# A change to a kernel

A Trainium2 kernel in raw Bass. Each change is traced through the code before it is run; then its result is given, and at the end why.

## The inputs

From the reference program:

~~~python
D_MODEL = 1024
BATCH = 1
SEQ = 1024
DEPTH = 1
DEC_BATCH = 8
DEC_SEQ = 16
PAST_LEN = 512
CHUNK = 64
QUERY_BLOCK = CHUNK
N_HEADS = 8
HEAD_DIM = 64
ATT_WIDTH = N_HEADS * HEAD_DIM
N_IDX_HEADS = 8
IDX_DIM = 64
MAX_TOPK = 256
D_RNN = D_MODEL
N_RNN_BLOCKS = 8
RNN_BLOCK = D_RNN // N_RNN_BLOCKS
CONV_WIDTH = 4
LRU_C = 8.0
N_GROUPS = 4
EXPERTS_PER_GROUP = 4
N_EXPERTS = N_GROUPS * EXPERTS_PER_GROUP
TOP_K_EXPERTS = 2
D_EXPERT = 256
ROPE_THETA = 10000.0
LN_EPS = 1e-5
DN_ALPHA = (2.0 * DEPTH) ** 0.25
DN_BETA = (8.0 * DEPTH) ** -0.25
SPLITS = (ATT_WIDTH, ATT_WIDTH, ATT_WIDTH, N_IDX_HEADS * IDX_DIM, IDX_DIM, N_IDX_HEADS,
          D_RNN, D_RNN, D_MODEL, D_MODEL)
D_IN_PROJ = int(sum(SPLITS))
SPLIT_POINTS = tuple(int(v) for v in np.cumsum(SPLITS)[:-1])
kernel_name = 'hybrid_dsa_rglru_hmoe_stream'
~~~

The reference program's inputs, by name, type and shape:

~~~text
x_prompt: float32 [1, 1024, 1024]
x_sample: float32 [8, 16, 1024]
cache_k: float32 [1, 8, 512, 8, 64]
cache_v: float32 [1, 8, 512, 8, 64]
cache_k_idx: float32 [1, 8, 512, 64]
state_conv: float32 [1, 8, 3, 1024]
state_h: float32 [1, 8, 1024]
w_in: float32 [1, 1024, 6216]
conv_w: float32 [1, 4, 1024]
conv_b: float32 [1, 1024]
w_rg_a: float32 [1, 8, 128, 128]
b_rg_a: float32 [1, 1024]
w_rg_x: float32 [1, 8, 128, 128]
b_rg_x: float32 [1, 1024]
lru_lambda: float32 [1, 1024]
w_branch_attn: float32 [1, 512, 1024]
w_branch_rnn: float32 [1, 1024, 1024]
w_out: float32 [1, 1024, 1024]
ln1_g: float32 [1, 1024]
ln1_b: float32 [1, 1024]
w_router_group: float32 [1, 1024, 4]
b_router_group: float32 [1, 4]
w_router_expert: float32 [1, 1024, 16]
b_router_expert: float32 [1, 16]
w_gate_up: float32 [1, 16, 1024, 512]
w_down: float32 [1, 16, 256, 1024]
ln2_g: float32 [1, 1024]
ln2_b: float32 [1, 1024]
~~~

## The kernel

This version passes the check below. Parts that the changes do not touch are left out, as marked.

~~~python
import numpy as np
import concourse.bass as bass
from concourse import mybir
D = 1024
KB = D // 128
PROMPT, BATCH_S, SEQ_S, PAST = 1024, 8, 16, 512
TP = PROMPT // 128
TOK = PROMPT + BATCH_S * SEQ_S
TT = TOK // 128
H, HD = 8, 64
CHUNK = 64
LS = PAST + SEQ_S
LK = PAST + 128
NSEL_P, NSEL_S = 256, LS // 4
RB, RC = 3, TOK // 3
E, DE = 16, 256
MS = 192
MR = MS // 2
MT_MAX = TOK // MS
GB, DB = 3, 3
ALPHA = 2.0 ** 0.25
EPS = 1e-5
BIG = 1e30
COL = dict(q=0, k=512, v=1024, qi=1536, ki=2048, xr=2120, gr=3144, ga=4168, gb=5192)
ZIN = 6216
CHUNKS = [("qi", 1536, 256), ("qi", 1792, 256), ("kw", 2048, 72), ("q", 0, 256), ("q", 256, 256),
          ("k", 512, 256), ("k", 768, 256), ("v", 1024, 256), ("v", 1280, 256)]
NCH = len(CHUNKS)
NV = 40
def host_constants():
    half = HD // 2
    freqs = (np.float32(10000.0) ** (-np.arange(half, dtype=np.float32) / np.float32(half))).astype(np.float32)
    pos = np.concatenate([np.arange(PROMPT), PAST + np.tile(np.arange(SEQ_S), BATCH_S)]).astype(np.float32)
# ... lines 34 to 42 left out
    misc = np.concatenate([ident, same_q, of_batch, np.tile(prio[None], (128, 1)), eps], axis=1)
# ... lines 44 to 46 left out
def build(nc, I, O):
    f32, f32r, bf16, i32 = mybir.dt.float32, mybir.dt.float32r, mybir.dt.bfloat16, mybir.dt.int32
    ALU, ACT, AX = mybir.AluOpType, mybir.ActivationFunctionType, mybir.AxisListType
    def sb(name, shape, at, dt=f32):
        return nc.alloc_sbuf_tensor_at(name, shape, dt, offset=at)
    sem_names = {}
    def sem(name):
        sem_names[name] = nc.alloc_semaphore(name)
        return sem_names[name]
    def wait(eng, s, v):
        if not isinstance(v, int) or v > 0:
            eng.wait_ge(s, v)
    A0 = 16512
    at = [A0]
    def small(name, shape, dt=f32, size=4):
        n = size
        for s in shape[1:]:
            n *= s
        t = sb(name, shape, at[0], dt)
        at[0] += (n + 31) // 32 * 32
        return t
    ROPE = small("rope", [128, TT, 128])
    MISC = small("misc", [128, 128 + 128 + 8 + 20 + 1])
    IDB = small("ident_bf16", [128, 128], bf16, 2)
    RBM = small("same_query_of_batch_bf16", [128, BATCH_S, 128], bf16, 2)
    JUNK = sb("compare_out", [128, 1024], at[0] - 2048, bf16)
    VEC = small("channel_vectors", [128, KB, NV])
    HB = small("half_gate_biases", [128, KB, 2])
    SPV = small("lru_rate", [128, KB, 8])
    WI = small("index_head_weights", [128, TT, H])
    RBIAS = small("router_bias", [128, 20])
    THR = small("threshold_bits", [128, 7], i32)
    CAND = small("candidate_bits", [128, 7], i32)
    KEEP = small("kept_bits", [128, 7], i32)
    CNT = small("counts", [128, 7])
    MX = small("row_max", [128, 8 * H + BATCH_S])
    NMX = small("minus_row_max", [128, 8 * H + BATCH_S])
    SUMS = small("row_sum", [128, 8 * H + BATCH_S])
    RSUM = small("inverse_row_sum", [128, 8 * H + BATCH_S])
    RTT = small("rope_tmp", [128, 256])
    A1 = at[0]
    IDENT = MISC[:, 0:128]
    SAMEQ = MISC[:, 128:256]
    OFB = MISC[:, 256:264]
    PRIO = MISC[:, 264:284]
# ... lines 92 to 98 left out
    END = 229344
    XH = sb("x_hi", [128, KB, TOK], XHo, f32r)
    XL = sb("x_lo", [128, KB, TOK], XLo, f32r)
    XIN = sb("x_in", [128, 3, D], R2)
    QT = sb("q_T", [128, 4, TOK], R2)
    KT = sb("k_T", [128, 4, TOK], R2 + 18432)
    QIT = sb("qi_T", [128, 4, TOK], R3)
    V = sb("v", [128, TT, 512], R3)
    KIT = sb("ki_T", [128, TOK], R4)
    QDB = sb("q_sample_pairs", [128, BATCH_S, 4, 32], R4)
# ... lines 109 to 113 left out
    SC = sb("scores", [128, o + LK], R5)
    BDEC = sb("mask_sample_bf16", [128, LK], R5 + 4 * (o + LK), bf16)
    B01 = sb("mask_tiles_0_1", [128, 256], R5 + 4 * (o + LK) + 2 * LK)
    WRAW = sb("w_raw", [128, 2, 4, 256], R6)
    WH = sb("w_hi", [128, 2, KB, 256], R6 + 8192, f32r)
    WL = sb("w_lo", [128, 2, KB, 256], R6 + 8192 + 16384, f32r)
    Z = sb("z", [128, 2, 256], R6 + 40960)
    ROT = sb("roped", [128, 2, 256], R6 + 43008)
    assert R6 + 45056 <= END, (R6 + 45056, END)
    b = R2
    RL = sb("relu_dots", [128, 4, 512], b)
    QDI = sb("qi_sample", [64, BATCH_S, H, SEQ_S], b + 8192)
    WQ = sb("w_query", [128, BATCH_S, 128], b + 12288)
    KIC = sb("ki_cache", [128, 2, 4, 64], b + 16384)
    KDI = sb("ki_cache_T", [64, 2, 512], b + 18432)
    RLD = sb("relu_dots_sample", [128, LK], b + 22528)
    QSEL = sb("wi_spread", [128, 128], b + 32256)
    WCOL = sb("wi_column", [128, BATCH_S], b + 25088)
    VIN = sb("vectors_in", [128, D], b + 25600)
    VTMP = sb("vec_tmp", [128, 10, KB], b + 30720)
    OWN = sb("own_new_keys", [128, 2, 128], b + 31232)
    AH = sb("attn_hi", [128, 4, TOK], R6, f32r)
    AL = sb("attn_lo", [128, 4, TOK], R2, f32r)
    P = sb("p", [128, 2, 1024], R6 + 18432)
    PT = sb("p_T", [128, 2, 1024], R6 + 18432 + 8192)
    ON = sb("attn_out", [128, 2, 512], R6 + 18432 + 16384)
    KC = sb("k_cache", [128, 4, 512], R2 + 36864)
    VC = sb("v_cache", [128, 2, 4, 512], R6 + 18432)
    KTD = sb("k_cache_T", [128, 4, 512], R2 + 36864 + 8192 - 0)
    PD = sb("p_sample", [128, LK], R6 + 18432 + 16384)
    PTD = sb("p_sample_T", [128, 5, 128], R6 + 18432 + 16384 + 2560)
    assert R6 + 18432 + 16384 + 5120 <= END
    RING = END - 12288 - 32
    RRAW = sb("ring_raw", [128, 2, 4, 128], RING)
    RHI = sb("ring_hi", [128, 2, 4, 128], RING + 4096, f32r)
    RLO = sb("ring_lo", [128, 2, 4, 128], RING + 8192, f32r)
    MERG = sb("merged", [128, KB, TOK], R2 + 18432)
    SG = sb("sigmoid", [128, TOK], A0)
    M2 = R2 + 18432 + 36864
    RNN = sb("rnn", [128, KB, TOK], M2)
    RNL = sb("rnn_lo", [128, KB, TOK], M2, f32r)
    W0 = M2 + 36864
    XP = sb("conv_in", [128, 3 + PROMPT + BATCH_S * 19], W0)
    ACC = sb("conv_acc", [128, 3 + PROMPT + BATCH_S * 19], W0 + 4736)
    TI = sb("gate_i", [128, TOK], W0 + 2 * 4736)
    SQ = sb("a_squared", [128, TOK], W0 + 2 * 4736 + 4608)
    assert W0 + 2 * 4736 + 2 * 4608 <= RING, (W0 + 2 * 4736 + 2 * 4608, RING)
    WRG = sb("w_rg", [128, 2, 128], W0 + 2 * 4736 + 2 * 4608)
    OUTC = sb("conv_and_h_out", [128, KB, 36], A1 - 1152)
    OUTR = sb("conv_and_h_rows", [36, D], R2 + 4608)
    XC = sb("conv_out", [128, TOK], R2)
    TA = sb("gate_a", [128, TOK], R2 + 4608)
    AA = sb("decay", [128, TOK], R2 + 9216)
    HH = sb("hidden", [128, TOK], R2 + 13824)
    RNH0 = sb("rnn_hi_0", [128, 4, TOK], R2, f32r)
    RNH1 = sb("rnn_hi_1", [128, 4, TOK], W0, f32r)
    MH = sb("merged_hi", [128, KB, TOK], XHo, f32r)
    ML = sb("merged_lo", [128, KB, TOK], R2 + 18432, f32r)
    YACC = sb("y", [128, TT, D], XLo)
    MT = sb("mix_T", [128, TOK], R2)
    X1T = sb("x1_T", [128, KB, TOK], R2 + 18432)
    LGT = sb("logits_T", [20, TOK], R2 + 8704)
    LNP = sb("ln_params", [128, 4, D], M2)
    C0 = M2 + 16384
    RLG = sb("router", [128, KB, 20], C0)
    LG = sb("logits", [128, TT, 20], C0 + 640)
# ... lines 180 to 182 left out
    BEFORE = sb("earlier_tokens", [128, 128], A0)
    ONES = sb("ones", [128, 128], A0 + 512)
    ST = sb("ln_stats", [128, TT, 54], A0 + 1024)
    SLOTF = sb("slot_f32", [128, 2, TT], A0 + 2976)
    SLOT = sb("slot", [128, 2, TT], A0 + 3072, i32)
    EOFF = sb("expert_offset", [128, 2, E], A0 + 3168)
    NMAXF = sb("largest_expert_f32", [128, 1], A0 + 3296)
    NMAX = sb("largest_expert", [128, 1], A0 + 3328, i32)
    M3 = C0 + 9216
    WG = [sb(f"w_gate_up_{i}", [128, KB, 2 * DE], a) for i, a in enumerate((M3, XHo, XHo + 16384))]
    WD = [sb(f"w_down_{i}", [128, 2, D], M3 + 16384 + 8192 * i) for i in range(DB)]
    assert M3 + 16384 + 8192 * DB <= END
    XG = sb("expert_rows", [MR, 2, 2, D], R2)
    XGT = sb("expert_rows_T", [128, 2, KB, MS], R2 + 18432)
    YE = sb("expert_out", [MR, 2, 2, D], R2 + 30720)
    HE = sb("expert_hidden", [128, 2, 2, MS], R2 + 47104)
    SE = sb("expert_silu", [128, 2, 2, MS], R2 + 50176)
    assert R2 + 50176 + 3072 <= M2
    ZERO = sb("zeros", [MR, D], W0 + 2 * 4736 + 4608)
    YG = sb("gathered_expert_out", [128, 4, 2, D], XHo)
    XS = nc.dram_tensor("x1_by_expert", (E * TOK, D), f32, kind="Internal").ap()
    YS = nc.dram_tensor("y_by_expert", (E * TOK, D), f32, kind="Internal").ap()
    XS_1, YS_1 = [a[0:E * MS, :].rearrange("(e h p) d -> e p h d", e=E, h=2) for a in (XS, YS)]
    XS_N, YS_N = [a[E * MS:, :].rearrange("(e j h p) d -> e j p h d", e=E, j=MT_MAX - 1, h=2) for a in (XS, YS)]
    WG_D = I["w_gate_up"].rearrange("e (k p) n -> e p k n", p=128)
    WD_D = I["w_down"].rearrange("e (k p) n -> e p k n", p=128)
    PS = nc.alloc_psum_tensor("psum", [128, 8, 512], f32)
# ... lines 210 to 219 left out
    s_ddot = sem("ddot")
    s_dexp = sem("dexp")
    s_dmax = sem("dmax")
    s_dot = sem("dot")
# ... lines 224 to 235 left out
    s_kdi = sem("kdi")
# ... lines 237 to 274 left out
    s_setup = sem("setup")
    s_sp = sem("sp")
# ... lines 277 to 280 left out
    s_vc = [sem(f"vc{i}") for i in range(2)]
    s_vec = sem("vec")
    s_vout = sem("vout")
    s_vps = sem("vps")
    s_wcol = sem("wcol")
    s_wl = sem("wl")
    s_wraw = [sem(f"wraw{i}") for i in range(2)]
    s_wrg = sem("wrg")
    s_x1 = sem("x1")
    s_xc = sem("xc")
    s_xh = sem("x_hi_ready")
    s_xin = [sem(f"xin{i}") for i in range(3)]
    s_xl = sem("x_lo_ready")
# ... lines 294 to 297 left out
    s_za = sem("za")
    s_zev = sem("zev")
    s_zt = sem("zt")
    s_ztev = sem("ztev")
# ... lines 302 to 338 left out
    s_ost = sem("overflow_out_stored")
    def w_cols(w, k0, nk, c0):
        return w.rearrange("(k p) n -> p k n", p=128)[:, k0:k0 + nk, c0:c0 + 128]
    pieces = []
# ... lines 343 to 357 left out
    NPIECE = len(pieces)
# ... lines 359 to 368 left out
    def bank_of(i, c):
        return PS[:, 3 * (i % 2) + c, 0:RC]
    def storing(gi):
        return CHUNKS[gi // TT][0] in ("k", "kw")
    def stores_before(gi, parity):
        return len([x for x in range(gi) if storing(x) and x % 2 == parity])
    def turned(gi):
        return len([x for x in range(gi + 1) if CHUNKS[x // TT][0] != "v"])
    NG = TT * NCH
    NTURN = turned(NG - 1)
    B_GI = 3 * TT
    UNITS = [(t, k0, min(512, 128 * (t + 1) - k0)) for t in range(2, TP) for k0 in range(0, 128 * (t + 1), 512)]
    DOTS = [(t, k0, n, h) for (t, k0, n) in UNITS for h in range(H)]
    ND = len(DOTS)
    XT0 = 2 * TT
    reader = {"ga": "act", "ba": "dve", "xr": "act", "gr": "act", "gb": "act", "br": "dve", "mx": "act"}
    def piece_done(p):
        i = max(i for i, b in enumerate(blocks) if b[2] <= p)
        if p == blocks[i][2] + blocks[i][3] - 1:
            return s_set, 3 * (i + 1)
        return s_rused, len([1 for _, _, p0, n in blocks for q in range(p0, p0 + n - 1) if q <= p])
    def reads_until(i, eng):
        return len([b for b in blocks[:i + 1] if reader[b[0]] == eng])
    def mm3(out, ah, al, bh, bl, first, last):
        nc.tensor.matmul(out, ah, bh, start=first, stop=False)
        nc.tensor.matmul(out, al, bh, start=False, stop=False)
        return nc.tensor.matmul(out, ah, bl, start=False, stop=last)
    def wk(name):
        return I["w_in"].rearrange("(k p) n -> p k n", p=128)
    def x_rows(t):
        return I["x_prompt"][128 * t:128 * t + 128, :] if t < TP else I["x_sample"]
    def overflowing(eng):
        return eng.value_load(NMAX[0:1, 0:1], min_val=0, max_val=TOK) > MS
    def route(dve, v, link):
        def bc(x, n):
            return x.unsqueeze(2).broadcast_to([128, TT, n])
        def first_max(x, mx, tmp, tm, hot, prio, n):
            link(v.tensor_reduce(mx, x, AX.X, ALU.max))
            link(v.tensor_tensor(tmp, x, bc(mx, n), ALU.is_equal))
            link(v.tensor_tensor(tmp, tmp, prio.unsqueeze(1).broadcast_to([128, TT, n]), ALU.mult))
            link(v.tensor_reduce(tm, tmp, AX.X, ALU.max))
            link(v.tensor_tensor(hot, tmp, bc(tm, n), ALU.is_equal))
        lg, le = LG[:, :, 0:4], LG[:, :, 4:20]
        first_max(lg, G1[:, 0, :], G4[:, 3, :, :], G1[:, 1, :], G4[:, 0, :, :], PRIO[:, 16:20], 4)
        v.tensor_tensor(G4[:, 1, :, :], lg, bc(G1[:, 0, :], 4), ALU.subtract).then_inc(s_rdif, 1)
        dve.wait_ge(s_rtx, 1)
        link(v.tensor_reduce(G1[:, 2, :], G4[:, 2, :, :], AX.X, ALU.add))
# ... lines 416 to 424 left out
        first_max(lm, G1[:, 8, :], G16[:, 3, :, :], G1[:, 7, :], G16[:, 4, :, :], PRIO[:, 0:16], 16)
        v.tensor_tensor(G1[:, 4, :], G1[:, 8, :], G1[:, 6, :], ALU.subtract).then_inc(s_rdif, 1)
        dve.wait_ge(s_rtx, 2)
        link(v.tensor_scalar(G1[:, 9, :], G1[:, 5, :], 1.0, None, ALU.add))
# ... lines 429 to 431 left out
        hot, before = (G16[:, 2, :, :], G16[:, 4, :, :]), G16[:, 6, :, :]
# ... lines 433 to 450 left out
    with nc.Block() as block:
        @block.sync
        def _(sp):
            sp.dma_start(MISC[:, :], I["c_misc"]).then_inc(s_misc, 16)
            rows = [("conv_w", 4), ("conv_b", 1), ("b_rg_a", 1), ("b_rg_x", 1),
                    ("lru_lambda", 1), ("state_conv", 24), ("state_h", 8)]
            for t in range(TT):
                wait(sp, s_xps, 2 * (t - 2))
                sp.dma_start(XIN[:, t % 3, :], x_rows(t)).then_inc(s_xin[t % 3], 16)
                if t == 2:
                    r = 0
                    for name, n in rows:
                        sp.dma_start(VIN[r:r + n, :], I[name]).then_inc(s_const, 16)
                        r += n
                    sp.dma_start(ROPE[:, :, :], I["c_rope"]).then_inc(s_const, 16)
                    sp.dma_start(RBIAS[:, 0:4], I["b_router_group"].broadcast_to([128, 4])).then_inc(s_const, 16)
                    sp.dma_start(RBIAS[:, 4:20], I["b_router_expert"].broadcast_to([128, 16])).then_inc(s_const, 16)
            def load_chunk(c):
                for half in range(2):
                    wait(sp, s_wl, 2 * (c - 1) + half + 1)
                    c0, w = CHUNKS[c][1:]
                    sp.dma_start(WRAW[:, half, :, 0:w],
                                 I["w_in"].rearrange("(k p) n -> p k n", p=128)[:, 4 * half:4 * half + 4, c0:c0 + w]
                                 ).then_inc(s_wraw[half], 16)
            load_chunk(0)
            load_chunk(1)
            for c, (name, c0, w) in enumerate(CHUNKS):
                if c >= 1 and c + 1 < NCH:
                    load_chunk(c + 1)
                if name == "kw":
                    sp.wait_ge(s_xl, XT0)
# ... lines 482 to 484 left out
                for t in range(TT):
                    gi = TT * c + t
                    if storing(gi):
# ... lines 488 to 491 left out
                        else:
                            dst = O["new_k_idx_prompt"][128 * t:128 * t + 128, :] if t < TP else O["new_k_idx_sample"]
                        sp.dma_start(dst, ROT[:, gi % 2, 0:(256 if name == "k" else 64)]).then_inc(s_kout[gi % 2], 16)
                if c == 3:
                    for b_ in range(2, BATCH_S):
# ... lines 497 to 502 left out
            for t in range(TT):
                sp.wait_ge(s_zev, TT * (NCH - 1) + t + 1)
                dst = O["new_v_prompt"][128 * t:128 * t + 128, :] if t < TP else O["new_v_sample"]
                sp.dma_start(dst, V[:, t, :]).then_inc(s_vout, 16)
            sp.wait_ge(s_vout, 16 * TT)
            sp.wait_ge(s_ot, TP)
# ... lines 509 to 599 left out
        def _(pool):
            g = nc.gpsimd
            step = [0]
            def link(ins):
                step[0] += 1
                ins.then_inc(s_pool, 1)
                pool.wait_ge(s_pool, step[0])
            def split_chunk(c):
                w = CHUNKS[c][2]
                for half in range(2):
                    pool.wait_ge(s_wraw[half], 16 * (c + 1))
                    wait(pool, s_za, TT * (c - 1))
                    ks = slice(4 * half, 4 * half + 4)
                    link(g.tensor_copy(WH[:, c % 2, ks, 0:w], WRAW[:, half, :, 0:w]))
                    g.tensor_tensor(WL[:, c % 2, ks, 0:w], WRAW[:, half, :, 0:w],
                                    WH[:, c % 2, ks, 0:w].bitcast(f32), ALU.subtract).then_inc(s_wl, 1)
            split_chunk(0)
            pool.wait_ge(s_xl, XT0)
            g.memset(WQ[:, :, :], 0.0).then_inc(s_setup, 1)
            for c, (name, c0, w) in enumerate(CHUNKS):
                if c + 1 < NCH:
                    split_chunk(c + 1)
                if name == "v":
                    continue
                nh = 1 if name == "kw" else 4
                for t in range(TT):
                    gi = TT * c + t
                    s = gi % 2
                    if gi == 0:
                        pool.wait_ge(s_const, 16 * 10)
                    pool.wait_ge(s_zev, gi + 1)
                    wait(pool, s_rot, gi)
                    wait(pool, s_zt, gi - 1)
                    if stores_before(gi, s):
                        pool.wait_ge(s_kout[s], 16 * stores_before(gi, s))
                    z = Z[:, s, 0:64 * nh].rearrange("p (h d) -> p h d", h=nh)
                    r = ROT[:, s, 0:64 * nh].rearrange("p (h d) -> p h d", h=nh)
# ... lines 637 to 645 left out
                    else:
                        g.tensor_tensor(r, r, tmp, ALU.add).then_inc(s_rot, 1)
            pool.wait_ge(s_dav, BATCH_S)
            g.memset(ZERO[:, :], 0.0).then_inc(s_zero, 1)
            for p_ in range(NPIECE):
                pool.wait_ge(s_rraw[p_ % 2], 16 * (p_ // 2 + 1))
                if p_ >= 2:
                    pool.wait_ge(*piece_done(p_ - 2))
                link(g.tensor_copy(RHI[:, p_ % 2, :, :], RRAW[:, p_ % 2, :, :]))
                g.tensor_tensor(RLO[:, p_ % 2, :, :], RRAW[:, p_ % 2, :, :],
                                RHI[:, p_ % 2, :, :].bitcast(f32), ALU.subtract).then_inc(s_rlo, 1)
            pool.wait_ge(s_slot, 1)
            with pool.If(overflowing(pool)):
                pool.wait_ge(s_st, 16 * 4)
                g.memset(XG[:, 0, 0, :], 0.0).then_inc(s_oz, 1)
                pool.wait_ge(s_of, 16 * E * (MT_MAX - 1) * 2)
            pool.wait_ge(s_fill, 16 * 2 * E)
            for t in range(TT):
                for c in range(2):
                    g.indirect_dma_start(XS, bass.IndirectOffsetOnAxis(SLOT[:, c, t:t + 1], 0), YACC[:, t, :], None
                                         ).then_inc(s_scat, 16)
            for i in range(2):
                pool.wait_ge(s_yst[i], 16 * (E // 2))
            def gather(ys):
                for t in range(TT):
                    wait(pool, s_comb, t - 3)
                    for c in range(2):
                        g.indirect_dma_start(YG[:, t % 4, c, :], None, ys,
                                             bass.IndirectOffsetOnAxis(SLOT[:, c, t:t + 1], 0)).then_inc(s_yg[t % 4], 16)
# ... lines 675 to 677 left out
            with pool.If(n_max > MS):
                pool.wait_ge(s_ost, 16 * E * (MT_MAX - 1))
                gather(YS)
        @block.tensor
        def _(pe):
# ... lines 683 to 698 left out
            pe.wait_ge(s_xl, XT0)
            pe.wait_ge(s_vec, 1)
            def transpose_group(gi):
                j = turned(gi)
                pe.wait_ge(s_rot, gi + 1)
                wait(pe, s_ztev, j - 2)
                for k in range(1 if CHUNKS[gi // TT][0] == "kw" else 2):
                    last = tr(PS[:, 4 + (j - 1) % 2, 128 * k:128 * k + 128], ROT[:, gi % 2, 128 * k:128 * k + 128], IDENT)
                last.then_inc(s_zt, 1)
            def indexer():
                pe.wait_ge(s_ztev, turned(B_GI - 1))
                for d, (t, k0, n, h) in enumerate(DOTS):
                    hp, r = h // 2, 64 * (h % 2)
                    wait(pe, s_relu, d - 3)
                    mm(PS[:, 4 + d % 4, 0:n], QIT[r:r + 64, hp, 128 * t:128 * t + 128],
                       KIT[r:r + 64, k0:k0 + n], start=True, stop=True).then_inc(s_dot, 1)
                pe.wait_ge(s_relu, ND)
                pe.wait_ge(s_wcol, 1)
                mm(PS[:, 4, 0:BATCH_S], QSEL[:, :], OFB, start=True, stop=True).then_inc(s_dps, 1)
                pe.wait_ge(s_wcol, 2)
                for b_ in range(BATCH_S):
                    pe.wait_ge(s_kic[b_ % 2], 16 * (b_ // 2 + 1))
                    wait(pe, s_kdi, b_)
                    for j in range(4):
                        last = tr(PS[0:64, 5, 128 * j:128 * j + 128], KIC[:, b_ % 2, j, :], IDENT)
                    last.then_inc(s_kit, 1)
                    pe.wait_ge(s_kdi, b_ + 1)
                    wait(pe, s_rld, b_)
                    q = QDI[:, b_, :, :].rearrange("d h q -> d (h q)")
                    mm(PS[:, 6, :], q, KDI[:, b_ % 2, :], start=True, stop=True)
                    mm(PS[:, 7, 0:128], q, KIT[0:64, PROMPT:TOK], start=True, stop=True).then_inc(s_ddot, 1)
                    pe.wait_ge(s_rld, b_ + 1)
                    mm(PS[:, 2, :], WQ[:, b_, :], RLD[:, 0:512], start=b_ == 0, stop=b_ == BATCH_S - 1)
                    mm(PS[:, 3, 0:128], WQ[:, b_, :], RLD[:, 512:LK], start=b_ == 0,
                       stop=b_ == BATCH_S - 1).then_inc(s_dacc, 1)
                pe.wait_ge(s_dsc, 1)
            for c, (name, c0, w) in enumerate(CHUNKS):
                pe.wait_ge(s_wl, 2 * (c + 1))
                for t in range(TT):
                    gi = TT * c + t
                    if gi == B_GI:
                        for g2 in (gi - 2, gi - 1):
                            transpose_group(g2)
                        indexer()
                    wait(pe, s_zev, gi - 3)
                    ts = slice(128 * t, 128 * t + 128)
                    for k in range(KB):
                        last = mm3(PS[:, gi % 4, 0:w], XH[:, k, ts], XL[:, k, ts], WH[:, c % 2, k, 0:w],
                                   WL[:, c % 2, k, 0:w], k == 0, k == KB - 1)
                    last.then_inc(s_za, 1)
                    if gi >= 2 and CHUNKS[(gi - 2) // TT][0] != "v" and not B_GI <= gi < B_GI + 2:
                        transpose_group(gi - 2)
            pe.wait_ge(s_ztev, NTURN)
            pe.wait_ge(s_zev, NG)
            for i in range(TP * H + 3):
# ... lines 754 to 790 left out
            for b_ in range(BATCH_S):
                pe.wait_ge(s_kc, 16 * (b_ + 1))
                for hp in range(4):
                    wait(pe, s_kctev, 4 * b_ + hp - 1)
                    for j in range(4):
                        last = tr(PS[:, 4 + hp % 2, 128 * j:128 * j + 128], KC[:, j, 128 * hp:128 * hp + 128], IDENT)
# ... lines 797 to 824 left out
            for i, (kind, n, p0, np_) in enumerate(blocks):
# ... lines 826 to 858 left out
                if kind == "gr":
                    pe.wait_ge(s_xc, n + 1)
                    pe.wait_ge(s_wrg, 32 * (n + 1))
                    for gt in range(2):
                        for c in range(RB):
                            j = 6 * n + 3 * gt + c
                            wait(pe, s_gate, j - 1)
                            mm(PS[:, 6 + j % 2, 0:RC], WRG[:, gt, :], XC[:, RC * c:RC * c + RC],
                               start=True, stop=True).then_inc(s_rg, 1)
                if kind == "mx":
                    for t in range(TT):
# ... lines 870 to 883 left out
            def router(c):
                pe.wait_ge(s_x1t, 6 * (c + 1))
                wait(pe, s_lgt, c - 1)
                for k in range(KB):
                    last = mm(PS[0:20, 4 + c % 2, 0:RC], RLG[:, k, :], X1T[:, k, RC * c:RC * c + RC],
                              start=k == 0, stop=k == KB - 1)
                last.then_inc(s_lgp, 1)
# ... lines 891 to 909 left out
            mm(PS[:, 5, 0:TT * E], ONES[:, :], G16[:, 6, :, :].rearrange("p t e -> p (t e)"), start=False, stop=True)
            mm(PS[:, 5, TT * E:TT * E + E], ONES[:, :], G16[:, 7, 0, :], start=True, stop=True).then_inc(s_pos, 1)
            def turn(e):
                pe.wait_ge(s_xgl[e % 2], 16 * (e // 2 + 1))
                for s in range(4):
                    wait(pe, s_xgt, 4 * e + s - 1)
                    for k in range(2):
                        for h in range(2):
                            c = MS * k + MR * h
                            last = tr(PS[:, 4 + s % 2, c:c + MR],
                                      XG[:, e % 2, h, 128 * (2 * s + k):128 * (2 * s + k) + 128], IDENT[0:MR, 0:MR])
                    last.then_inc(s_xt, 1)
            def gate_up(wg, xgt, bank):
                for m in range(4):
                    for k in range(KB):
                        last = mm(PS[:, bank + m // 2, MS * (m % 2):MS * (m % 2) + MS], wg[:, k, 128 * m:128 * m + 128],
                                  xgt[:, k, :], start=k == 0, stop=k == KB - 1)
                    yield m, last
# ... lines 928 to 971 left out
        def _(act):
            a_ = nc.scalar.activation
            step = [0]
            def link(ins):
                step[0] += 1
                ins.then_inc(s_act, 1)
                act.wait_ge(s_act, step[0])
            for i in range(XT0):
                act.wait_ge(s_xps, i + 1)
                t, hf = divmod(i, 2)
                a_(XH[:, 4 * hf:4 * hf + 4, 128 * t:128 * t + 128],
                   PS[:, i % 4, :].rearrange("p (k n) -> p k n", k=4), ACT.Copy).then_inc(s_xh, 1)
            act.wait_ge(s_vec, 1)
            lam = VEC[:, :, 7]
            link(a_(VTMP[:, 0, :], lam, ACT.Abs))
# ... lines 987 to 989 left out
            def store_turned(gi):
                c, t = divmod(gi, TT)
                name, c0, _ = CHUNKS[c]
                j = turned(gi)
                act.wait_ge(s_zt, j)
                ps = PS[:, 4 + (j - 1) % 2, :]
                ts = slice(128 * t, 128 * t + 128)
                if name == "kw":
                    a_(KIT[:, ts], ps[:, 0:128], ACT.Copy).then_inc(s_ztev, 1)
                    return
                hp0 = (c0 - COL[name]) // 128
                if t < TP or name == "k":
                    dst = {"q": QT, "k": KT, "qi": QIT}[name]
                    a_(dst[:, hp0:hp0 + 2, ts], ps[:, 0:256].rearrange("p (k n) -> p k n", k=2), ACT.Copy).then_inc(s_ztev, 1)
                    return
                for hp in range(2):
                    for r in range(2):
                        src = ps[64 * r:64 * r + 64, 128 * hp:128 * hp + 128].rearrange("p (b q) -> p b q", q=SEQ_S)
                        if name == "qi":
                            dst = QDI[:, :, 2 * (hp0 + hp) + r, :]
                        else:
                            dst = QDB[64 * r:64 * r + 64, :, hp0 + hp, SEQ_S * r:SEQ_S * r + SEQ_S]
                        last = a_(dst, src, ACT.Copy)
                last.then_inc(s_ztev, 1)
            def indexer():
                for d, (t, k0, n, h) in enumerate(DOTS):
                    act.wait_ge(s_dot, d + 1)
                    wait(act, s_sc, d - 3)
                    a_(RL[:, d % 4, 0:n], PS[:, 4 + d % 4, 0:n], ACT.Relu, scale=HD ** -0.5).then_inc(s_relu, 1)
                for b_ in range(BATCH_S):
                    act.wait_ge(s_kit, b_ + 1)
                    wait(act, s_ddot, b_ - 1)
                    a_(KDI[:, b_ % 2, :], PS[0:64, 5, :], ACT.Copy).then_inc(s_kdi, 1)
                    act.wait_ge(s_ddot, b_ + 1)
                    wait(act, s_dacc, b_)
                    a_(RLD[:, :], PS[:, 6:8, :].rearrange("p a b -> p (a b)")[:, 0:LK], ACT.Relu,
                       scale=HD ** -0.5).then_inc(s_rld, 1)
            act.wait_ge(s_xl, XT0)
            for gi in range(NG + 2):
                if gi == B_GI:
                    store_turned(gi - 2)
                    store_turned(gi - 1)
                    indexer()
                if gi < NG:
                    c, t = divmod(gi, TT)
                    name, c0, w = CHUNKS[c]
                    act.wait_ge(s_za, gi + 1)
                    ps = PS[:, gi % 4, :]
                    if name == "v":
                        if c == NCH - 2 and t == 0:
                            act.wait_ge(s_dacc, BATCH_S)
                        a_(V[:, t, c0 - COL["v"]:c0 - COL["v"] + 256], ps[:, 0:256], ACT.Copy).then_inc(s_zev, 1)
                    else:
                        wait(act, s_rot, gi - 1)
                        if name == "kw":
                            a_(WI[:, t, :], ps[:, 64:72], ACT.Copy, scale=H ** -0.5)
                            a_(Z[:, gi % 2, 0:64], ps[:, 0:64], ACT.Copy).then_inc(s_zev, 1)
                        else:
                            a_(Z[:, gi % 2, :], ps[:, 0:256], ACT.Copy).then_inc(s_zev, 1)
                if gi == B_GI:
                    act.wait_ge(s_sc, ND)
# ... lines 1051 to 1057 left out
            for i in range(TP * H + 3):
# ... lines 1059 to 1066 left out
                if 1 <= i <= TP * H and (i - 1) % 2 == 0:
# ... lines 1068 to 1070 left out
                    wait(act, s_av, a - 1)
                    a_(PT[:, 0, 0:n], PS[:, 4:6, :].rearrange("p a b -> p (a b)")[:, 0:n], ACT.Copy).then_inc(s_ptev[0], 1)
                if i % H == 2 and i > H:
                    t = i // H - 1
                    act.wait_ge(s_ot, t + 1)
                    a_(AH[:, :, 128 * t:128 * t + 128], PS[:, 7, :].rearrange("p (k n) -> p k n", k=4),
                       ACT.Copy).then_inc(s_ah, 1)
            for b_ in range(BATCH_S):
                for hp in range(4):
                    act.wait_ge(s_kct, 4 * b_ + hp + 1)
                    if hp == 0:
                        wait(act, s_dqk, b_)
                    a_(KTD[:, hp, :], PS[:, 4 + hp % 2, :], ACT.Copy).then_inc(s_kctev, 1)
                a = TP * H + b_
                act.wait_ge(s_dmax, b_ + 1)
# ... lines 1086 to 1091 left out
                a_(PTD[:, :, :], PS[:, 2:4, :].rearrange("p a b -> p (a b)")[:, 0:LK].rearrange("p (k n) -> p k n", k=5),
                   ACT.Copy).then_inc(s_dptev, 1)
                act.wait_ge(s_dav, b_ + 1)
                for r in range(2):
# ... lines 1096 to 1101 left out
            for i, (kind, n, p0, np_) in enumerate(blocks):
                if reader[kind] == "act":
                    for c in range(RB):
# ... lines 1105 to 1107 left out
                        if kind in ("ga", "gb"):
                            if c == 0:
                                wait(act, s_vblk, n if kind == "ga" else KB + n)
                            last = a_(SG[:, cs], ps, ACT.Sigmoid)
                        elif kind == "gr":
# ... lines 1113 to 1141 left out
                if kind == "gr":
# ... lines 1143 to 1159 left out
                    if n == KB - 1:
                        for k in range(KB):
# ... lines 1162 to 1164 left out
                            dst = (RNH0 if k < 4 else RNH1)[:, k % 4, :]
                            a_(dst, RNN[:, k, :], ACT.Copy).then_inc(s_rh, 1)
                if kind == "gb" and n == KB - 1:
                    for k in range(KB):
                        act.wait_ge(s_vblk, 2 * KB - (KB - 1 - k))
                        if k == 0:
                            act.wait_ge(s_set, 3 * i + 3)
                        a_(MH[:, k, :], MERG[:, k, :], ACT.Copy).then_inc(s_mhi, 1)
                if kind == "mx" and n == KB - 1:
                    act.wait_ge(s_oc, 1)
                    for hf in range(2):
                        a_(OUTR[:, 512 * hf:512 * hf + 512], PS[0:36, 6 + hf, :], ACT.Copy).then_inc(s_or, 1)
                    act.wait_ge(s_var, 1)
                    a_(ST[:, :, 50:51], ST[:, :, 49:50], ACT.Sqrt, bias=MISC[:, 284:285]).then_inc(s_std, 1)
            def store_logits(c):
                act.wait_ge(s_lgp, c + 1)
                a_(LGT[:, RC * c:RC * c + RC], PS[0:20, 4 + c % 2, 0:RC], ACT.Copy).then_inc(s_lgt, 1)
            for j in range(2 * TT):
                t, hf = divmod(j, 2)
                act.wait_ge(s_x1p, j + 1)
                a_(X1T[:, 4 * hf:4 * hf + 4, 128 * t:128 * t + 128],
                   PS[:, j % 4, :].rearrange("p (k n) -> p k n", k=4), ACT.Copy).then_inc(s_x1t, 1)
                if j in (9, 15):
                    store_logits(j // 6 - 1)
# ... lines 1189 to 1194 left out
            def store_turned_rows(e):
                for s in range(4):
                    act.wait_ge(s_xt, 4 * e + s + 1)
                    if s == 0:
                        wait(act, s_gu, e - 1)
                    a_(XGT[:, e % 2, 2 * s:2 * s + 2, :], PS[:, 4 + s % 2, 0:2 * MS].rearrange("p (k n) -> p k n", k=2),
                       ACT.Copy).then_inc(s_xgt, 1)
            store_turned_rows(0)
            for e in range(E):
# ... lines 1204 to 1209 left out
                if e < TT:
                    if e == 0:
                        act.wait_ge(s_scat, 16 * 2 * TT)
                    a_(YACC[:, e, :], YACC[:, e, :], ACT.Copy, scale=ALPHA).then_inc(s_alpha, 1)
            with act.If(overflowing(act)):
                with act.Fori(0, E * (MT_MAX - 1)) as tile:
# ... lines 1216 to 1226 left out
        def _(dve):
            v = nc.vector
            step = [0]
            def link(ins):
                step[0] += 1
                ins.then_inc(s_dve, 1)
                dve.wait_ge(s_dve, step[0])
            for i in range(XT0):
# ... lines 1235 to 1237 left out
                v.tensor_tensor(XL[:, ks, ts], PS[:, i % 4, :].rearrange("p (k n) -> p k n", k=4),
                                XH[:, ks, ts].bitcast(f32), ALU.subtract).then_inc(s_xl, 1)
            dve.wait_ge(s_vps, 1)
            v.tensor_copy(VEC[:, :, :], PS[:, 4, 0:KB * NV].rearrange("p (k n) -> p k n", k=KB)).then_inc(s_vec, 1)
            dve.wait_ge(s_vec, 1)
            v.tensor_scalar(HB[:, :, :], VEC[:, :, 5:7], 0.5, None, ALU.mult)
            T_ = lambda j: VTMP[:, j, :]
# ... lines 1245 to 1258 left out
            v.tensor_scalar(SPV[:, :, 0], T_(6), -4.0, None, ALU.mult)
            v.tensor_scalar(SPV[:, :, 1], T_(6), 4.0, None, ALU.mult)
            link(v.tensor_copy(IDB[:, :], IDENT))
            v.memset(B01[64:128, :], 0.0)
            v.memset(B01[0:64, 0:192], 0.0)
            v.memset(B01[0:64, 192:256], -BIG)
            for d, (t, k0, n, h) in enumerate(DOTS):
                dve.wait_ge(s_relu, d + 1)
                if d == 0:
                    dve.wait_ge(s_zev, B_GI)
                sc = SC[:, SOFF[t] + k0:SOFF[t] + k0 + n]
                if h == 0:
                    v.tensor_scalar(sc, RL[:, d % 4, 0:n], WI[:, t, 0:1], None, ALU.mult).then_inc(s_sc, 1)
                else:
                    dve.wait_ge(s_sc, d)
                    v.scalar_tensor_tensor(sc, RL[:, d % 4, 0:n], WI[:, t, h:h + 1], sc, ALU.mult, ALU.add).then_inc(s_sc, 1)
            dve.wait_ge(s_sc, ND)
# ... lines 1276 to 1278 left out
            v.tensor_tensor(QSEL[:, :].rearrange("p (h q) -> p h q", h=H), SAMEQ.rearrange("p (h q) -> p h q", h=H),
                            WI[:, TP, :].unsqueeze(2).broadcast_to([128, H, SEQ_S]), ALU.mult).then_inc(s_wcol, 1)
            dve.wait_ge(s_dps, 1)
            link(v.tensor_copy(WCOL[:, :], PS[:, 4, 0:BATCH_S]))
            dve.wait_ge(s_setup, 1)
            for b_ in range(BATCH_S):
                cs = slice(SEQ_S * b_, SEQ_S * b_ + SEQ_S)
# ... lines 1286 to 1299 left out
            def count():
                for j, (t, o_, n, c0_) in enumerate(tiles):
                    link(v.tensor_scalar(JUNK[:, 0:n], SC[:, o_:o_ + n], CAND[:, j:j + 1].bitcast(f32), c0_, ALU.is_ge,
                                         ALU.add, accum_out=CNT[:, j:j + 1]))
# ... lines 1304 to 1325 left out
            for i in range(TP * H + 3):
# ... lines 1327 to 1351 left out
                if i % H == 2 and i > H:
                    t = i // H - 1
                    dve.wait_ge(s_ah, t + 1)
                    v.tensor_tensor(AL[:, :, 128 * t:128 * t + 128], PS[:, 7, :].rearrange("p (k n) -> p k n", k=4),
                                    AH[:, :, 128 * t:128 * t + 128].bitcast(f32), ALU.subtract).then_inc(s_al, 1)
            for b_ in range(BATCH_S):
                a = TP * H + b_
# ... lines 1359 to 1370 left out
            for i, (kind, n, p0, np_) in enumerate(blocks):
# ... lines 1372 to 1379 left out
                if kind == "br":
# ... lines 1381 to 1388 left out
                    if n == KB - 1:
                        for k in range(KB):
                            dve.wait_ge(s_mhi, k + 1)
                            v.tensor_tensor(ML[:, k, :], MERG[:, k, :], MH[:, k, :].bitcast(f32), ALU.subtract).then_inc(s_msp, 1)
                if kind == "ba" and n == KB - 1:
                    v.memset(XP[:, 0:3], 0.0).then_inc(s_xp0, 1)
# ... lines 1395 to 1434 left out
                    def block_stats(j):
                        n_, t_ = divmod(j, TT)
                        dve.wait_ge(s_mix, j + 1)
                        return v.bn_stats(ST[:, t_, 6 * n_:6 * n_ + 6], YACC[:, t_, 128 * n_:128 * n_ + 128])
# ... lines 1439 to 1506 left out
_DEPTH_FREE = {
# ... lines 1508 to 1514 left out
_OUTPUTS = [
# ... lines 1516 to 1522 left out
def kernel(**inputs):
# ... lines 1524 to 1526 left out
    arrays, I, O = {}, {}, {}
    data = {k: np.ascontiguousarray(np.asarray(inputs[k]).reshape(s)) for k, s in _DEPTH_FREE.items()}
    data.update(host_constants())
    for name, a in data.items():
        arrays["in_" + name] = a
        I[name] = nc.dram_tensor("in_" + name, a.shape, mybir.dt.from_np(a.dtype), kind="ExternalInput").ap()
    for name, shape, _ in _OUTPUTS:
        O[name] = nc.dram_tensor("out_" + name, shape, mybir.dt.float32, kind="ExternalOutput").ap()
# ... lines 1535 to 1538 left out
~~~

## The check

Each version is built for the chip and then run in the instruction-level simulator with its race detector on. The run must end, and the outputs must be finite and agree with the reference within bounds. A version can fail by a data race, a semaphore race, a deadlock, NaN or inf, wrong values, a read of memory that it has not written, or a refusal by the build. The simulator fills memory that was never written with NaN and refuses most reads of bytes that still belong to an earlier tile.

## Change 1, to the kernel above

~~~diff
--- before.py
+++ after.py
@@ -122,14 +122,15 @@
     assert R6 + 45056 <= END, (R6 + 45056, END)
     b = R2
     RL = sb("relu_dots", [128, 4, 512], b)
-    QDI = sb("qi_sample", [64, BATCH_S, H, SEQ_S], b + 8192)
+    QDI = sb("qi_sample", [128, BATCH_S, H, SEQ_S], b + 8192)
     WQ = sb("w_query", [128, BATCH_S, 128], b + 12288)
     KIC = sb("ki_cache", [128, 2, 4, 64], b + 16384)
-    KDI = sb("ki_cache_T", [64, 2, 512], b + 18432)
+    KDI = sb("ki_cache_T", [128, 2, 512], b + 18432)
     RLD = sb("relu_dots_sample", [128, LK], b + 22528)
     QSEL = sb("wi_spread", [128, 128], b + 32256)
     WCOL = sb("wi_column", [128, BATCH_S], b + 25088)
     VIN = sb("vectors_in", [128, D], b + 25600)
+    KIZ = sb("ki_T_below", [128, TOK], b + 25600)
     VTMP = sb("vec_tmp", [128, 10, KB], b + 30720)
     OWN = sb("own_new_keys", [128, 2, 128], b + 31232)
     AH = sb("attn_hi", [128, 4, TOK], R6, f32r)
@@ -284,6 +285,7 @@
     s_vps = sem("vps")
     s_wcol = sem("wcol")
     s_wl = sem("wl")
+    s_wh = sem("wh")
     s_wraw = [sem(f"wraw{i}") for i in range(2)]
     s_wrg = sem("wrg")
     s_x1 = sem("x1")
@@ -381,6 +383,7 @@
     DOTS = [(t, k0, n, h) for (t, k0, n) in UNITS for h in range(H)]
     ND = len(DOTS)
     XT0 = 2 * TT
+    DVE_SPLITS = 4
     reader = {"ga": "act", "ba": "dve", "xr": "act", "gr": "act", "gb": "act", "br": "dve", "mx": "act"}
     def piece_done(p):
         i = max(i for i, b in enumerate(blocks) if b[2] <= p)
@@ -604,21 +607,21 @@
                 step[0] += 1
                 ins.then_inc(s_pool, 1)
                 pool.wait_ge(s_pool, step[0])
-            def split_chunk(c):
+            def low_chunk(c):
                 w = CHUNKS[c][2]
                 for half in range(2):
-                    pool.wait_ge(s_wraw[half], 16 * (c + 1))
-                    wait(pool, s_za, TT * (c - 1))
+                    pool.wait_ge(s_wh, 2 * c + half + 1)
                     ks = slice(4 * half, 4 * half + 4)
-                    link(g.tensor_copy(WH[:, c % 2, ks, 0:w], WRAW[:, half, :, 0:w]))
                     g.tensor_tensor(WL[:, c % 2, ks, 0:w], WRAW[:, half, :, 0:w],
                                     WH[:, c % 2, ks, 0:w].bitcast(f32), ALU.subtract).then_inc(s_wl, 1)
-            split_chunk(0)
             pool.wait_ge(s_xl, XT0)
+            pool.wait_ge(s_vec, 1)
+            for half in (QDI[64:128, :, :, :], KDI[64:128, :, :], KIT[64:128, :], KIZ[0:64, :]):
+                link(g.memset(half, 0.0))
             g.memset(WQ[:, :, :], 0.0).then_inc(s_setup, 1)
             for c, (name, c0, w) in enumerate(CHUNKS):
-                if c + 1 < NCH:
-                    split_chunk(c + 1)
+                if DVE_SPLITS <= c + 1 < NCH:
+                    low_chunk(c + 1)
                 if name == "v":
                     continue
                 nh = 1 if name == "kw" else 4
@@ -707,11 +710,11 @@
                 last.then_inc(s_zt, 1)
             def indexer():
                 pe.wait_ge(s_ztev, turned(B_GI - 1))
+                pe.wait_ge(s_setup, 1)
                 for d, (t, k0, n, h) in enumerate(DOTS):
-                    hp, r = h // 2, 64 * (h % 2)
                     wait(pe, s_relu, d - 3)
-                    mm(PS[:, 4 + d % 4, 0:n], QIT[r:r + 64, hp, 128 * t:128 * t + 128],
-                       KIT[r:r + 64, k0:k0 + n], start=True, stop=True).then_inc(s_dot, 1)
+                    mm(PS[:, 4 + d % 4, 0:n], QIT[:, h // 2, 128 * t:128 * t + 128],
+                       (KIZ if h % 2 else KIT)[:, k0:k0 + n], start=True, stop=True).then_inc(s_dot, 1)
                 pe.wait_ge(s_relu, ND)
                 pe.wait_ge(s_wcol, 1)
                 mm(PS[:, 4, 0:BATCH_S], QSEL[:, :], OFB, start=True, stop=True).then_inc(s_dps, 1)
@@ -726,7 +729,7 @@
                     wait(pe, s_rld, b_)
                     q = QDI[:, b_, :, :].rearrange("d h q -> d (h q)")
                     mm(PS[:, 6, :], q, KDI[:, b_ % 2, :], start=True, stop=True)
-                    mm(PS[:, 7, 0:128], q, KIT[0:64, PROMPT:TOK], start=True, stop=True).then_inc(s_ddot, 1)
+                    mm(PS[:, 7, 0:128], q, KIT[:, PROMPT:TOK], start=True, stop=True).then_inc(s_ddot, 1)
                     pe.wait_ge(s_rld, b_ + 1)
                     mm(PS[:, 2, :], WQ[:, b_, :], RLD[:, 0:512], start=b_ == 0, stop=b_ == BATCH_S - 1)
                     mm(PS[:, 3, 0:128], WQ[:, b_, :], RLD[:, 512:LK], start=b_ == 0,
@@ -976,7 +979,14 @@
                 step[0] += 1
                 ins.then_inc(s_act, 1)
                 act.wait_ge(s_act, step[0])
+            def high_chunk(c, half):
+                w, ks = CHUNKS[c][2], slice(4 * half, 4 * half + 4)
+                act.wait_ge(s_wraw[half], 16 * (c + 1))
+                wait(act, s_za, TT * (c - 1))
+                a_(WH[:, c % 2, ks, 0:w], WRAW[:, half, :, 0:w], ACT.Copy).then_inc(s_wh, 1)
             for i in range(XT0):
+                if i in (8, 12):
+                    high_chunk(0, (i - 8) // 4)
                 act.wait_ge(s_xps, i + 1)
                 t, hf = divmod(i, 2)
                 a_(XH[:, 4 * hf:4 * hf + 4, 128 * t:128 * t + 128],
@@ -995,7 +1005,8 @@
                 ps = PS[:, 4 + (j - 1) % 2, :]
                 ts = slice(128 * t, 128 * t + 128)
                 if name == "kw":
-                    a_(KIT[:, ts], ps[:, 0:128], ACT.Copy).then_inc(s_ztev, 1)
+                    a_(KIT[0:64, ts], ps[0:64, 0:128], ACT.Copy)
+                    a_(KIZ[64:128, ts], ps[64:128, 0:128], ACT.Copy).then_inc(s_ztev, 1)
                     return
                 hp0 = (c0 - COL[name]) // 128
                 if t < TP or name == "k":
@@ -1006,7 +1017,7 @@
                     for r in range(2):
                         src = ps[64 * r:64 * r + 64, 128 * hp:128 * hp + 128].rearrange("p (b q) -> p b q", q=SEQ_S)
                         if name == "qi":
-                            dst = QDI[:, :, 2 * (hp0 + hp) + r, :]
+                            dst = QDI[0:64, :, 2 * (hp0 + hp) + r, :]
                         else:
                             dst = QDB[64 * r:64 * r + 64, :, hp0 + hp, SEQ_S * r:SEQ_S * r + SEQ_S]
                         last = a_(dst, src, ACT.Copy)
@@ -1019,7 +1030,7 @@
                 for b_ in range(BATCH_S):
                     act.wait_ge(s_kit, b_ + 1)
                     wait(act, s_ddot, b_ - 1)
-                    a_(KDI[:, b_ % 2, :], PS[0:64, 5, :], ACT.Copy).then_inc(s_kdi, 1)
+                    a_(KDI[0:64, b_ % 2, :], PS[0:64, 5, :], ACT.Copy).then_inc(s_kdi, 1)
                     act.wait_ge(s_ddot, b_ + 1)
                     wait(act, s_dacc, b_)
                     a_(RLD[:, :], PS[:, 6:8, :].rearrange("p a b -> p (a b)")[:, 0:LK], ACT.Relu,
@@ -1033,6 +1044,8 @@
                 if gi < NG:
                     c, t = divmod(gi, TT)
                     name, c0, w = CHUNKS[c]
+                    if t in (0, 3) and c + 1 < NCH:
+                        high_chunk(c + 1, t // 3)
                     act.wait_ge(s_za, gi + 1)
                     ps = PS[:, gi % 4, :]
                     if name == "v":
@@ -1262,10 +1275,21 @@
             v.memset(B01[64:128, :], 0.0)
             v.memset(B01[0:64, 0:192], 0.0)
             v.memset(B01[0:64, 192:256], -BIG)
+            def low_chunk(c):
+                w = CHUNKS[c][2]
+                for half in range(2):
+                    ks = slice(4 * half, 4 * half + 4)
+                    dve.wait_ge(s_wh, 2 * c + half + 1)
+                    v.tensor_tensor(WL[:, c % 2, ks, 0:w], WRAW[:, half, :, 0:w], WH[:, c % 2, ks, 0:w].bitcast(f32),
+                                    ALU.subtract).then_inc(s_wl, 1)
+            for c in range(DVE_SPLITS - 1):
+                low_chunk(c)
             for d, (t, k0, n, h) in enumerate(DOTS):
                 dve.wait_ge(s_relu, d + 1)
                 if d == 0:
                     dve.wait_ge(s_zev, B_GI)
+                if d == 8:
+                    low_chunk(DVE_SPLITS - 1)
                 sc = SC[:, SOFF[t] + k0:SOFF[t] + k0 + n]
                 if h == 0:
                     v.tensor_scalar(sc, RL[:, d % 4, 0:n], WI[:, t, 0:1], None, ALU.mult).then_inc(s_sc, 1)
~~~

### Trace

1. The diff, hunk by hunk.
 - QDI and KDI grow from 64 to 128 partitions. New KIZ [128, TOK] lies at b + 25600, under VIN's address.
 - New semaphore `s_wh`, and `DVE_SPLITS = 4`.
 - Pool: `split_chunk` becomes `low_chunk`, which does only the subtraction, and only for chunks with `DVE_SPLITS <= c + 1 < NCH`. Memsets of QDI/KDI/KIT [64:128] and KIZ [0:64] are added before the WQ memset.
 - PE: `indexer` waits for `s_setup`. Dots contract over 128 partitions with KIT or KIZ, and the sample dots use KIT's 128 partitions.
 - ACT: `high_chunk` writes WH and increments `s_wh`, at i = 8 and 12 of the x loop and at t = 0 and 3 of each chunk. The kw store goes to KIT [0:64] and KIZ [64:128]; QDI and KDI writes are sliced to [0:64].
 - DVE: `low_chunk` for chunks 0, 1, 2 before the dots, and for chunk 3 inside the dots loop at `d == 8`.

2. Addresses. KIZ takes 1152 * 4 = 4608 bytes, so b + 25600 to b + 30208. RLD ends at b + 22528 + 2560 = b + 25088, WCOL at b + 25120, and VTMP starts at b + 30720. Only VIN (b + 25600 to b + 29696) is shared. KDI's two slots end at b + 22528, where RLD begins. QDI ends at b + 12288, within XIN's third slot. Total space does not grow.

3. Do the new memsets hit live bytes? Pool waits `pool.wait_ge(s_xl, XT0)`, and XL is computed from the transposes of XIN, so XIN has been read before QDI [64:128] is cleared. It also waits `s_vec` 1, incremented by the DVE copy of PS bank 4 after `s_vps`; the transposes that read VIN are left out, but VEC is their product. ACT's KIZ write also comes after its own `act.wait_ge(s_vec, 1)`. Closed by those waits.

4. Are all 128 contracted partitions written? KIT [64:128] and KIZ [0:64] are zero, and the four memsets are linked before the WQ memset increments `s_setup`, for which PE waits. An even head multiplies QIT's upper half by KIT's zeros; an odd head multiplies the lower half by KIZ's zeros. For samples, QDI [64:128] and KDI [64:128] are zero. The Pool lines filling ROT columns 64:128 for kw are left out, but the old code already read KIT [64:128] from that transpose for odd heads. The arithmetic agrees. KIZ is overwritten by KT only from chunk 5 on, after ACT has passed every `s_dot` wait.

5. Does ACT block in the x loop? At i = 8, `high_chunk(0, 0)` waits `s_wraw[0]` 16. SP issues that load after `x_rows(8)`, which waits `s_xps` 2 * 6 = 12. With ACT stopped after i = 7, banks i % 4 have been freed up to i = 7, so PE can finish i = 8 to 11, which makes exactly 12 transposes. PE's own wait in that loop is left out; four-bank reuse permits the count. At i = 12 the other half is already issued. No cycle is shown here.

6. Chunks 0 to 2, counting `s_wl`.
 - Chunk 0: `s_wh` reaches 2 in the x loop; DVE `low_chunk(0)` gives `s_wl` = 2. PE's c = 0 wait of 2 is met, and SP's `load_chunk(1)` waits (1 and 2) are met.
 - Chunk 1: ACT at gi = 0 and 3 gives `s_wh` = 4; DVE gives `s_wl` = 4. PE's c = 1 wait of 4 is met.
 - Chunk 2: ACT at gi = 9 and 12, after `s_za` 9, gives `s_wh` = 6; DVE gives `s_wl` = 6. PE's c = 2 wait of 6 is met.
 WH and WL reuse is ordered, since `s_wh` 5 follows ACT's `s_za` wait and DVE waits for `s_wh`.

7. Chunk 3. SP's `load_chunk(3)` runs at c = 2 after `s_wl` 5 and 6. ACT at gi = 18 and 21 writes WH[:, 1] and brings `s_wh` to 8. The high part is therefore ready. Who raises `s_wl` to 7 and 8? Pool at c = 2 tests `4 <= 3`, which is false, so it never takes chunk 3. Pool's first `low_chunk` is chunk 4, at its c = 3. The only writer for chunk 3 is DVE: `if d == 8: low_chunk(DVE_SPLITS - 1)`.

8. When can DVE reach d = 8? Each pass begins with `dve.wait_ge(s_relu, d + 1)`, so d = 0 needs `s_relu` 1 and d = 8 needs 9. ACT increments `s_relu` inside its `indexer()` after `act.wait_ge(s_dot, d + 1)`. PE increments `s_dot` only inside its own `indexer()`.

9. When does PE enter `indexer()`? B_GI = 3 * 9 = 27, so gi == B_GI falls at c = 3, t = 0. The chunk loop reads `for c, (name, c0, w) in enumerate(CHUNKS):`, then `pe.wait_ge(s_wl, 2 * (c + 1))`, and only then `for t in range(TT):` with `if gi == B_GI:`. At c = 3 PE therefore waits for `s_wl` 8 before the first dot.

10. Can another increment lift `s_wl` from 6 to 8? Pool's `low_chunk(4)` waits `s_wh` 9. ACT's ninth `s_wh` is `high_chunk(4, 0)` at gi = 27, t = 0, which follows `indexer()` in ACT's program; ACT is stopped there on `s_dot` 1. It also needs `s_wraw[0]` 80, from SP's `load_chunk(4)`, which itself waits `s_wl` 7. Both routes pass through the same stop. Before the change the Pool split chunk 3 during its c = 2, with no dependence on dots, so PE's early wait was satisfied.

11. Final state: `s_wl` = 6, `s_wh` = 8, `s_dot` = 0, `s_relu` = 0. PE waits for `s_wl` 8, DVE at d = 0 for `s_relu` 1, and ACT for `s_dot` 1. Pool is held on later counts. The Trainium skill describes an unsatisfiable set of semaphore waits as a usual cause of a kernel hang, and this is a closed ring of them.

12. Remaining places. Two engines now increment `s_wl`, but Pool's first increment would follow ACT's indexer, whose `s_sc` waits lie beyond DVE's d = 8, so the thresholds are not confused. New operands are legal: ACT copies SBUF to an f32r tile, and the Pool memsets touch SBUF only. No earlier unordered access shows in the printed lines.

13. Weighing: the memory and arithmetic changes hold on the printed lines. The cycle PE (`s_wl` 8) → DVE (d = 8) → ACT (`s_relu`) → PE (`s_dot`) is met on every schedule at the start of chunk 3, before any output depends on the indexer. The forecast is a deadlock.

Verdict before the run: it deadlocks (chance of passing: 2 in 100).

### Result

The version deadlocked.

~~~text
DeadlockException: Deadlock detected!
simulate(): machine quiescent with 15 timeline(s) still parked — deadlock:
  Core 0: ACT waits for PE, PE waits for PL, PL waits for ACT.
  The program has branches, so an instruction said to be still to come may never run.
  Core 0: ACT is stuck at I-12149 (Activation, kernel.py:1008): zt (Sem199) is 25 and must be >= 26. PE I-3112 (Matmult, ker
~~~

## Trying a fix

Steps 7 and 9: ACT's `s_zt` 26 is the transpose of gi 25, behind PE's `s_wl` 8. Chunk 3 must be split before the dots. The same slip follows: Pool's `low_chunk(4)` needs `s_wh` 10 from gi 30, while ACT at gi 29 needs `s_rot` 28; t = 1 supplies it.

~~~diff
--- before.py
+++ after.py
@@ -1045,6 +1045,6 @@
                     c, t = divmod(gi, TT)
                     name, c0, w = CHUNKS[c]
-                    if t in (0, 3) and c + 1 < NCH:
-                        high_chunk(c + 1, t // 3)
+                    if t < 2 and c + 1 < NCH:
+                        high_chunk(c + 1, t)
                     act.wait_ge(s_za, gi + 1)
                     ps = PS[:, gi % 4, :]
@@ -1283,5 +1283,5 @@
                     v.tensor_tensor(WL[:, c % 2, ks, 0:w], WRAW[:, half, :, 0:w], WH[:, c % 2, ks, 0:w].bitcast(f32),
                                     ALU.subtract).then_inc(s_wl, 1)
-            for c in range(DVE_SPLITS - 1):
+            for c in range(DVE_SPLITS):
                 low_chunk(c)
             for d, (t, k0, n, h) in enumerate(DOTS):
@@ -1289,6 +1289,4 @@
                 if d == 0:
                     dve.wait_ge(s_zev, B_GI)
-                if d == 8:
-                    low_chunk(DVE_SPLITS - 1)
                 sc = SC[:, SOFF[t] + k0:SOFF[t] + k0 + n]
                 if h == 0:
~~~

DVE raises `s_wl` to 8 from `s_wh` 7 and 8, with no dot involved. ACT reaches `s_wh` 10 at gi 28, before its wait for `s_rot` 27, which Pool met in chunk 2; the later Pool chunks follow the same count. `s_za` still guards the reused halves, and Pool's increments of `s_wl` follow those of DVE. The remaining risk lies in left-out SP waits and in the new memsets, which have not yet been shown free of races. Chance of passing: 85 in 100.

The patched version passed the check.

The passing run bears out the `s_wl` cure. The second cycle rests on the code alone, since no run tested either hunk by itself; nothing was run on a chip. "Chunk 3 must be split before the dots" is too strong: PE's wait for `s_wl` could move below `indexer()`. The patch cures the fault but gives up chunk 3's subtraction among the dots and moves ACT's second half copy from t = 3 to t = 1.

## Why change 1 failed

Work that feeds a wait must not need anything that the waiting engine does after that wait. In the kernel before the change, the PE's wait was met because Pool's `split_chunk(3)` ran during its c = 2, free of the dots. The rule comes from the code; the Trainium skill's page on hangs lists unsatisfiable semaphore waits, so a chip would hang too.

The trace in hindsight. The forecast was right, by the right cause: steps 7 and 9 found that DVE alone supplies `s_wl` 7 and 8, behind PE's own wait.

Step 10, "ACT is stopped there on `s_dot` 1", and step 11, "ACT for `s_dot` 1", are false. ACT stops earlier, in `store_turned(25)`, on `s_zt`. In the run, the closing edge of step 13, "PE (`s_dot`)", is therefore `s_zt`. The printed ring takes the route of step 10: PE waits on Pool for `s_wl`, and Pool's `low_chunk(4)` waits on ACT for `s_wh` 9. The route through DVE is closed as well, but the printed part of the message does not name it.

Step 2's "Only VIN" "is shared" leaves out KT, which lies over KIZ too; step 4 takes KT into account.

The trace missed the second cycle, Pool on `s_wh` 10 against ACT on `s_rot` 28; the patched version does not have it.

Steps 3, 4 and 5 leaned on left-out lines. That `s_zt` reached 25 settles the doubt in step 5 about the x loop, and the patched version, which keeps the new memsets and operands, passed.

To carry over. When work that one engine did ahead of time moves to other engines at a point inside a later phase, list every wait standing before that phase on each engine, and check that the moved increment does not itself need that phase to start. After finding one cycle, continue the count past it, as with the second half of chunk 4 here.
